# A change to a kernel

A Trainium2 kernel in raw Bass. Each change is traced through the code before it is run; then its result is given, and at the end why.

## The inputs

From the reference program:

~~~python
D_MODEL = 1024
BATCH = 1
SEQ = 1024
DEPTH = 1
GRID_W = 64
CTX_LEN = 256
HEAD_DIM = 64
A_HEADS = 8
A_KV_HEADS = 2
A_WINDOW = 128
A_BLOCK = 128
B_HEADS = 8
NA_MAX_KH = 8
NA_KW = 16
NA_ROW_BLOCK = 2
A_WIDTH = A_HEADS * HEAD_DIM
A_KV_WIDTH = A_KV_HEADS * HEAD_DIM
B_WIDTH = B_HEADS * HEAD_DIM
MIX_WIDTH = A_WIDTH + B_WIDTH
IN_COLS = A_WIDTH + 2 * A_KV_WIDTH + 3 * B_WIDTH
FFN_HIDDEN = -(-8 * D_MODEL // (3 * 256)) * 256
N_MOD = 6
ROPE_BASE = 10000.0
EPS = 1e-6
CHUNK = 64
N_MIXERS = 4
GLA_HEADS = 4
GLA_DK = (D_MODEL // 2) // GLA_HEADS
GLA_DV = D_MODEL // GLA_HEADS
GLA_GATE_RANK = 16
GLA_TAU = 16.0
GLA_IN = 2 * GLA_HEADS * GLA_DK + 2 * GLA_HEADS * GLA_DV + GLA_GATE_RANK
POOL_WINDOWS = (2, 4, 8, 16)
POOL_GROUPS = len(POOL_WINDOWS)
POOL_GW = D_MODEL // POOL_GROUPS
SSD_DINNER = 2 * D_MODEL
SSD_HEADDIM = 64
SSD_HEADS = SSD_DINNER // SSD_HEADDIM
SSD_GROUPS = 4
SSD_HPG = SSD_HEADS // SSD_GROUPS
SSD_STATE = 128
SSD_CONV = 4
SB_HEADS = 16
def setup_inputs(seed=0):
    out = dict(first_inputs(seed))
    for name, value in second_inputs(seed + 1).items():
        if name != "x":
            out[name + "_2"] = value
    return out
def setup_inputs(seed=0):
    import zlib
    import numpy as np
    out = dict(_drawn_inputs(seed))
    spreads = {}
    factors = {'norm1_g': 3.813,
     'qn_a': 8.0,
     'kn_a': 8.0,
     'sink_a': 8.0,
     'qn_b': 8.0,
     'kn_b': 8.0,
     'rpb_b': 8.0,
     'on_a': 3.027,
     'on_b': 3.03,
     'ffn_norm_w_2': 4.519,
     'final_norm_w_2': 2.851,
     'gla_norm_w_2': 5.305,
     'ffn_conv_b_2': 4.504}
    for name, (base, spread) in spreads.items():
        noise = np.random.default_rng([zlib.crc32(name.encode()), seed]).standard_normal(out[name].shape)
        drawn = base * np.exp(spread * noise) if base else spread * noise
        out[name] = __import__('jax').numpy.asarray(drawn.astype(out[name].dtype))
    for name, factor in factors.items():
        out[name] = (out[name] * factor).astype(out[name].dtype)
    return out
~~~

## The kernel

This version passes the check below. Parts that the changes do not touch are left out, as marked.

~~~python
from contextlib import ExitStack
import numpy as np
import concourse.bass as bass
from concourse import mybir
F = mybir.dt.float32
R = mybir.dt.float32r
BF = mybir.dt.bfloat16
ALU = mybir.AluOpType
ACT = mybir.ActivationFunctionType
AX = mybir.AxisListType.X
KB = 1024
BIG = 1.0e30
C_ID, C_ONE, C_BLK, C_PERM, C_SUF, C_DV, C_ML, C_MR = [128 * i for i in range(8)]
C_IND = 1024
C_EPS = 1026
C_N = 1032
V_BMOD, V_N1, V_QA, V_KA, V_QB, V_KB, V_ONA, V_ONB = 0, 48, 56, 57, 58, 59, 60, 64
V_N2, V_MIX, V_FFN, V_FIN, V_GLN, V_CW, V_CB = 68, 76, 84, 92, 100, 108, 240
V_N = 288
M_MOD, M_CMOD, M_G1, M_GC, M_QA, M_QB, M_G2, M_RAW = 0, 48, 64, 72, 80, 81, 82, 96
M_N = 144
DNG = [5, 5, 4, 4, 4]
NH = 22
def slab_plan():
    plan = [("mod", m) for m in range(16)]
    plan += [("in", m) for m in range(18)]
    plan += [("out", m) for m in range(8)]
    def ffn(gu, dn):
        out, h = [], 0
        order = ffn_order()
        for kind, a in order:
            if kind == "gu":
                out += [(gu + "g", a), (gu + "u", a)]
            else:
                out += [(dn, a * 8 + m) for m in range(8)]
        return out
# ... lines 37 to 40 left out
    plan += ffn("f2", "d2")
    return plan
def ffn_order():
    order, done, start = [], 0, 0
    for g, n in enumerate(DNG):
        while done < min(start + n + 1, NH):
            order.append(("gu", done))
            done += 1
        order.append(("dn", g))
        start += n
    return order
def exp_and_ln():
    return lambda e: None
def activation(*a, **k):
    return lambda e: e.activation(*a, **k)
def matmul(*a, **k):
    return lambda e: e.matmul(*a, **k)
def memset(*a, **k):
    return lambda e: e.memset(*a, **k)
def reciprocal(*a, **k):
    return lambda e: e.reciprocal(*a, **k)
def scalar_tensor_tensor(*a, **k):
    return lambda e: e.scalar_tensor_tensor(*a, **k)
def tensor_copy(*a, **k):
    return lambda e: e.tensor_copy(*a, **k)
def tensor_reduce(*a, **k):
    return lambda e: e.tensor_reduce(*a, **k)
def tensor_scalar(*a, **k):
    return lambda e: e.tensor_scalar(*a, **k)
def tensor_tensor(*a, **k):
    return lambda e: e.tensor_tensor(*a, **k)
def tensor_tensor_reduce(*a, **k):
    return lambda e: e.tensor_tensor_reduce(*a, **k)
def transpose(*a, **k):
    return lambda e: e.transpose(*a, **k)
def build(nc, T, out):
    B0 = 16512
    names = {}
    def at(name, off, shape, dt):
        return nc.alloc_sbuf_tensor_at(name, shape, dt, offset=off)
# ... lines 81 to 97 left out
    A_RAW, A_W = o, o + 12 * KB
# ... lines 99 to 101 left out
    AH = o
    hh = at("hh", o, [128, 8, 1024], R); o += 32 * KB
    hl = at("hl", o, [128, 8, 1024], R); o += 32 * KB
    U = o
    with ExitStack() as ctx:
        sem = lambda n: ctx.enter_context(nc.semaphore(n))
        S = [ctx.enter_context(nc.psum_tensor(f"S{i}", [128, 1024], F)) for i in range(3)]
        M = [ctx.enter_context(nc.psum_tensor(f"M{i}", [128, 512], F)) for i in range(2)]
        class Queue:
            def __init__(self, name):
                self.name, self.sem, self.n, self.items, self.seen = name, sem("s_" + name), 0, [], {}
            def wait(self, *toks):
                for s, v in toks:
                    if self.seen.get(s.name, 0) < v:
                        self.seen[s.name] = v
                        self.items.append(lambda e, s=s, v=v: e.wait_ge(s, v))
            def run(self, f, *toks):
                self.wait(*toks)
                self.items.append(f)
            def op(self, f, *toks):
                self.wait(*toks)
                self.n += 1
                self.items.append(lambda e: f(e).then_inc(self.sem, 1))
                return (self.sem, self.n)
        pe, act, dve, pool, sp = (Queue(n) for n in ("pe", "act", "dve", "pool", "sp"))
        def load(s, n, dst, src, *toks):
            sp.run(lambda e: e.dma_start(dst, src).then_inc(s, 16), *toks)
            return (s, 16 * n)
        class Ring:
            def __init__(self, n):
                self.n, self.i, self.readers, self.held = n, 0, [()] * n, None
            def take(self):
                if self.i % self.n == self.held:
                    self.i += 1
                k = self.i % self.n
                self.i += 1
                return k, self.readers[k]
        slots = Ring(3)
        mslot = Ring(2)
        plan = slab_plan()
        s_raw = [sem(f"s_raw{i}") for i in range(3)]
        raw_free, w_free = {}, {}
        loaded, split = {}, {}
        cur = {"load": 0, "split": 0, "w": 0}
        raw_gate, w_gate = [], []
        def src_of(kind, m):
            if kind == "raw":
                return T["w_modT"][m], 1024
            if kind == "mod":
                return T["w_mod0"][m], 1024
            if kind in ("d1", "d2"):
                g = m // 8
                k0, k = sum(DNG[:g]), DNG[g]
                return T["w_" + kind][m % 8][:, 128 * k0:128 * (k0 + k)], 128 * k
            return T["w_" + kind][m], 1024
        def load_slab():
            i = cur["load"]
            if i >= (len(plan) if raw_gate else 34):
                return
            cur["load"] += 1
            src, n = src_of(*plan[i])
            j = i % 3
            loaded[i] = load(s_raw[j], i // 3 + 1, raw[:, j, 0:n], src, *(raw_free[i - 3] if i >= 3 else ()), *raw_gate)
        def split_slab():
            i = cur["split"]
            if i >= len(plan):
                return
            cur["split"] += 1
            if plan[i][0] in ("mod", "raw"):
                return
            n, j, k = src_of(*plan[i])[1], i % 3, cur["w"] % 2
            free = w_free.get(cur["w"] - 2, ()) + tuple(w_gate)
            cur["w"] += 1
            h = wh[:, k, :, :].rearrange("p a b -> p (a b)")[:, 0:n]
            l = wl[:, k, :, :].rearrange("p a b -> p (a b)")[:, 0:n]
            r = raw[:, j, 0:n]
            a = act.op(activation(h, r, ACT.Copy), loaded[i], *free)
            b = pool.op(tensor_tensor(l, r, h.bitcast(F), ALU.subtract), a, loaded[i], *free)
            raw_free[i] = (a, b)
            split[i] = (k, cur["w"] - 1, (a, b))
            load_slab()
        at_slab = {"i": 0, "hold": 34}
        def next_slab(kind, ahead=2):
            i = at_slab["i"]
            at_slab["i"] += 1
            assert plan[i][0] == kind, (plan[i], kind)
            if i >= at_slab["hold"]:
                at_slab["hold"] = len(plan)
            while cur["split"] < min(i + ahead, at_slab["hold"]):
                split_slab()
            return split[i]
        class Product:
            def __init__(self, kind, kt, mm, hi, lo, toks, ctx_act=None, ahead=2):
                self.k_, self.w_i, wt = next_slab(kind, ahead)
                self.kt, self.mm, self.hi, self.lo, self.toks, self.cx = kt, mm, hi, lo, toks, ctx_act
                self.j, free = slots.take()
                pe.wait(*wt, *free)
                if ctx_act is not None:
                    self.jc, cfree = mslot.take()
                    pe.wait(*cfree)
            def step(self, k, count=False):
                kt, mm, j = self.kt, self.mm, self.j
                pe.wait(*self.toks[k])
                wk, vk = wh[:, self.k_, k, 0:mm], wl[:, self.k_, k, 0:mm]
                for n, (w, x) in enumerate(((wk, self.hi), (wk, self.lo), (vk, self.hi))):
                    st_, en = k == 0 and n == 0, k == kt - 1 and n == 2
                    fs = [matmul(S[j][0:mm, c:c + 512], w, x[:, k, c:c + 512], start=st_, stop=en) for c in (0, 512)]
                    if self.cx is not None:
                        fs.append(matmul(M[self.jc][0:mm, 0:256], w, self.cx[n % 2][:, k, :], start=st_, stop=en))
                    for f in fs[:-1]:
                        pe.run(f)
                    if en or (count and n == 2):
                        self.tok = pe.op(fs[-1])
                    else:
                        pe.run(fs[-1])
                if k == kt - 1:
                    w_free[self.w_i] = (self.tok,)
                return (pe.sem, pe.n)
        def gemm(kind, kt, mm, hi, lo, toks, fill=(), done=None, ctx_act=None):
            p = Product(kind, kt, mm, hi, lo, toks, ctx_act)
            fill = list(fill)
            for k in range(kt):
                t = p.step(k, done is not None)
                if done is not None:
                    done.append(t)
                if fill:
                    f = fill.pop(0)
                    if f is not None:
                        f()
            return (p.j, p.tok) if ctx_act is None else (p.j, p.jc, p.tok)
        def gemm_pair(kinds, mms, hi, lo, toks, ctx_act=None):
            a = Product(kinds[0], 8, mms[0], hi, lo, toks, ctx_act)
            b = Product(kinds[1], 8, mms[1], hi, lo, toks, ctx_act, ahead=1)
            for k in range(4):
                a.step(k)
                b.step(k)
            for k in range(4, 8):
                a.step(k)
            while cur["split"] < at_slab["i"] + 1:
                split_slab()
            for k in range(4, 8):
                b.step(k)
            if ctx_act is not None:
                return (a.j, a.jc, a.tok), (b.j, b.jc, b.tok)
            return (a.j, a.tok), (b.j, b.tok)
        def all_of(toks):
            return tuple(x for t in toks for x in t)
        s_c = sem("s_c")
        load(s_c, 1, cst[:, :], T["cst"])
        load(s_c, 2, vec[:, :], T["vec"])
        t_c = load(s_c, 3, csl[:, :], T["cc"])
        ID = cst[:, C_ID:C_ID + 128]
        EPS = cst[:, C_EPS:C_EPS + 1]
        hch = at("hch", U, [128, 8, 256], R)
        hcl = at("hcl", U + 8 * KB, [128, 8, 256], R)
        P_QB, P_KA, P_KB, P_V = U, U + 16 * KB, U + 21 * KB, U + 41 * KB
        P_QA, P_CS = U + 66 * KB, U + 82 * KB
        P_SQ, P_RS, P_RP, P_VT = U + 90 * KB, U + 95 * KB, U + 100 * KB, U + 100 * KB
# ... lines 260 to 264 left out
        cs = at("cs", P_CS, [128, 2, 1024], F)
        sq = at("sq", P_SQ, [128, 1280], F)
        rs = at("rs", P_RS, [128, 1280], F)
        rp = at("rp", P_RP, [128, 1024], F)
# ... lines 269 to 285 left out
        j, _ = slots.take()
        jc, _ = mslot.take()
        for k in range(8):
            a, free = xqr.take()
            t = act.op(activation(xq[:, a, :], xw[:, k, :], ACT.Square), t_xw[k], *free)
            pe.wait(t, t_c)
            for c, d in ((0, S[j][:, 0:512]), (512, S[j][:, 512:1024]), (1024, M[jc][:, 0:256])):
                f = (matmul(
                    d, cst[:, C_ONE:C_ONE + 128], xq[:, a, c:c + min(512, 1280 - c)], start=k == 0, stop=k == 7))
                if c == 1024:
                    t_ms = pe.op(f)
# ... lines 297 to 300 left out
        act.op(activation(rs[:, 0:1024], S[j][:, :], ACT.Ln, bias=EPS), t_ms)
        t = act.op(activation(rs[:, 1024:1280], M[jc][:, 0:256], ACT.Ln, bias=EPS))
        slots.readers[j] = mslot.readers[jc] = (t,)
        t_rs = act.op(activation(rs[:, :], rs[:, :], ACT.Exp, scale=-0.5), t)
        t_xr = []
# ... lines 306 to 309 left out
        pe.wait(t_sil, *mfree)
        for m in range(16):
            while cur["split"] <= m:
                split_slab()
            for k in range(8):
                f = (matmul(
                    M[jm][:, 2 * m:2 * m + 2], raw[:, m % 3, 128 * k:128 * k + 128], csl[:, 2 * k:2 * k + 2],
                    start=k == 0, stop=k == 7))
                pe.wait(loaded[m])
                if k == 7:
                    t = pe.op(f)
                else:
                    pe.run(f)
            raw_free[m] = (t,)
            load_slab()
        at_slab["i"] = 16
        mp = M[jm][:, 0:32].rearrange("p (m c) -> p c m", c=2)
        t1 = dve.op(tensor_tensor(mv[:, M_MOD:M_MOD + 16], mp[:, 0, :], vec[:, V_BMOD:V_BMOD + 16], ALU.add), t)
        t2 = dve.op(tensor_tensor(mv[:, M_CMOD:M_CMOD + 16], mp[:, 1, :], vec[:, V_BMOD:V_BMOD + 16], ALU.add))
        mslot.readers[jm] = (t1, t2)
        t1 = dve.op(scalar_tensor_tensor(mv[:, M_G1:M_G1 + 8], mv[:, M_MOD + 8:M_MOD + 16], 1.0,
                                                     vec[:, V_N1:V_N1 + 8], ALU.add, ALU.mult), t2)
        t_g = dve.op(scalar_tensor_tensor(mv[:, M_GC:M_GC + 8], mv[:, M_CMOD + 8:M_CMOD + 16], 1.0,
                                                      vec[:, V_N1:V_N1 + 8], ALU.add, ALU.mult), t1)
        t_h = []
        for k in range(8):
            xk = xw[:, k, :]
            ta = act.op(activation(xk[:, 0:1024], xk[:, 0:1024], ACT.Identity,
                        bias=mv[:, M_MOD + k:M_MOD + k + 1], scale=mv[:, M_G1 + k:M_G1 + k + 1]), t_g, t_xr[k])
            tb = act.op(activation(xk[:, 1024:1280], xk[:, 1024:1280], ACT.Identity,
                        bias=mv[:, M_CMOD + k:M_CMOD + k + 1], scale=mv[:, M_GC + k:M_GC + k + 1]))
            dve.op(tensor_copy(hh[:, k, :], xk[:, 0:1024]), tb)
            tc_ = dve.op(tensor_copy(hch[:, k, :], xk[:, 1024:1280]))
            td = (pool if k % 2 else dve).op(tensor_tensor(hl[:, k, :], xk[:, 0:1024], hh[:, k, :].bitcast(F), ALU.subtract), tc_, tb)
            te = dve.op(tensor_tensor(hcl[:, k, :], xk[:, 1024:1280], hch[:, k, :].bitcast(F), ALU.subtract), tc_)
            t_h.append((te, td))
        units = [("k", ka[:, :], vec[:, V_KA:V_KA + 1], True)]
        units += [("k", kb[:, m, :], vec[:, V_KB:V_KB + 1], False) for m in range(4)]
        units += [("v", m, None, False) for m in range(5)]
        units += [("q", qa[:, m, :], mv[:, M_QA:M_QA + 1], True) for m in range(4)]
        units += [("q", qb[:, m, :], mv[:, M_QB:M_QB + 1], False) for m in range(4)]
        t_ready = {}
        free_sq, free_vt, free_rp = [()], [()], [()]
        st = {}
        def stage0(u):
            kind, dst, g, rope = units[u]
            cx = kind != "q"
            if u == 0:
                st["pair"] = gemm_pair(("in", "in"), (128, 128), hh, hl, t_h, ctx_act=(hch, hcl))
            if u < 2:
                j, jc, t = st["pair"][u]
            elif cx:
                j, jc, t = gemm("in", 8, 128, hh, hl, t_h, ctx_act=(hch, hcl))
            else:
                j, t = gemm("in", 8, 128, hh, hl, t_h)
                jc = None
            w = 1280 if cx else 1024
            if kind == "v":
                d = (sq if dst % 2 else vt)[:, :]
                dve.wait(*free_vt[0], *free_rp[0], *free_sq[0])
            else:
                d = dst
            if u == len(units) - 4:
                st["ctx_done"] = t
            tt = dve.op(tensor_copy(d[:, 0:1024], S[j][:, :]), t)
            slots.readers[j] = (tt,)
            if cx:
                tt = dve.op(tensor_copy(d[:, 1024:1280], M[jc][:, 0:256]))
                mslot.readers[jc] = (tt,)
            st[u] = tt
        def stage1(u):
            kind, dst, g, rope = units[u]
            j, free = slots.take()
            cx = kind != "q"
            if cx:
                jc, cfree = mslot.take()
                pe.wait(*cfree)
            pe.wait(*free)
            if kind == "v":
                pe.wait(st[u])
                src = sq if dst % 2 else vt
                for i in range(10):
                    d = S[j][:, 128 * i:128 * i + 128] if i < 8 else M[jc][:, 128 * (i - 8):128 * (i - 7)]
                    f = transpose(d, src[:, 128 * i:128 * i + 128], ID)
                    if i == 9:
                        t = pe.op(f)
                    else:
                        pe.run(f)
                if dst % 2:
                    free_sq[0] = (t,)
                else:
                    free_vt[0] = (t,)
                c = 128 * dst
                act.op(activation(vv[:, 0:8, c:c + 128], S[j][:, :].rearrange("p (a b) -> p a b", b=128), ACT.Copy), t)
                tt = act.op(activation(vv[:, 8:10, c:c + 128], M[jc][:, 0:256].rearrange("p (a b) -> p a b", b=128), ACT.Copy))
                slots.readers[j] = mslot.readers[jc] = (tt,)
                t_ready[u] = (tt,)
                return
            w = 1280 if cx else 1024
            t = act.op(activation(sq[:, 0:w], dst[:, 0:w], ACT.Square), st[u], *free_sq[0])
            pe.wait(t)
            blk = cst[:, C_BLK:C_BLK + 128]
            pe.run(matmul(S[j][:, 0:512], blk, sq[:, 0:512], start=True, stop=True))
            f = matmul(S[j][:, 512:1024], blk, sq[:, 512:1024], start=True, stop=True)
            if cx:
                pe.run(f)
                t = pe.op(matmul(M[jc][:, 0:256], blk, sq[:, 1024:1280], start=True, stop=True))
            else:
                t = pe.op(f)
            free_sq[0] = (t,)
            w = 1280 if cx else 1024
            tt = act.op(activation(rs[:, 0:1024], S[j][:, :], ACT.Ln, bias=EPS), t, *st.get("rs_free", ()))
            slots.readers[j] = (tt,)
            if cx:
                tt = act.op(activation(rs[:, 1024:1280], M[jc][:, 0:256], ACT.Ln, bias=EPS))
                mslot.readers[jc] = (tt,)
            tt = act.op(activation(rs[:, 0:w], rs[:, 0:w], ACT.Exp, scale=-0.5), tt)
            tt = dve.op(scalar_tensor_tensor(dst[:, 0:w], dst[:, 0:w], g, rs[:, 0:w], ALU.mult, ALU.mult), tt, t_qg, st[u])
            st["rs_free"] = (tt,)
            st[u, "n"] = tt
            t_ready[u] = (tt,)
        def stage2(u):
            kind, dst, g, rope = units[u]
            if not rope:
                return
            j, free = slots.take()
            pe.wait(st[u, "n"], *free)
            pm = cst[:, C_PERM:C_PERM + 128]
            pe.run(matmul(S[j][:, 0:512], pm, dst[:, 0:512], start=True, stop=True))
            t = pe.op(matmul(S[j][:, 512:1024], pm, dst[:, 512:1024], start=True, stop=True))
            ta = dve.op(tensor_tensor(rp[:, :], S[j][:, :], cs[:, 1, :], ALU.mult), t, t_cs, *free_rp[0], *free_vt[0])
            slots.readers[j] = (ta,)
            tb = pool.op(tensor_tensor(dst[:, 0:1024], dst[:, 0:1024], cs[:, 0, :], ALU.mult), t, t_cs, st[u, "n"])
            tb = pool.op(tensor_tensor(dst[:, 0:1024], dst[:, 0:1024], rp[:, :], ALU.add), ta, tb)
            free_rp[0] = (tb,)
            t_ready[u] = (tb,)
        nu = len(units)
        for s in range(nu + 2):
            if s < nu:
                stage0(s)
            if 1 <= s <= nu:
                stage1(s - 1)
            if s >= 2:
                stage2(s - 2)
        pp = at("pp", AH, [128, 3, 896], F)
        pth = at("pth", AH + 11 * KB, [128, 2, 7, 128], R)
        ptl = at("ptl", AH + 18 * KB, [128, 2, 7, 128], R)
        qs = at("qs", AH + 25 * KB, [128, 2, 1024], R)
        qx = at("qx", AH + 33 * KB, [128, 1024], R)
        kh = at("kh", AH + 41 * KB, [128, 2, 1280], R)
        kl = at("kl", AH + 51 * KB, [128, 2, 1280], R)
        ohl = at("ohl", AH + 61 * KB, [128, 2, 4, 64], F)
        vh = at("vh", U + 98 * KB, [128, 2, 10, 128], R)
        bt = at("bt", A_RAW, [128, 2, 1472], F)
        cb = at("cb", A_W, [128, 1024], F)
        mr = at("mr", A_W + 4 * KB, [128, 3, 1024], F)
        oa = at("oa", P_CS, [128, 8, 512], F)
        ob = at("ob", P_QA, [128, 8, 512], F)
        p1 = (st[nu - 1], *st["rs_free"], *free_sq[0], *free_vt[0], *free_rp[0])
        t_cb = load(sem("s_cb"), 1, cb[:, :], T["c_row"].to_broadcast([128, 1024]), *p1)
        t_sk = load(sem("s_sk"), 1, snk[:, 0:8], T["sink"].to_broadcast([128, 8]))
# ... lines 471 to 475 left out
        def mod_load(n):
            if n < 32:
                st["mr", n] = load(s_mr[n % 3], n // 3 + 1, mr[:, n % 3, :], T["w_modT"][n], *p1,
                                   *mr_free.get(n - 3, ()))
        def mod_col(n, half):
            r, c = slice(512 * half, 512 * half + 512), mv[:, M_RAW + 16 + n:M_RAW + 17 + n]
            t = dve.op(tensor_tensor_reduce(mr[:, n % 3, r], mr[:, n % 3, r], cb[:, r], 1.0, c if half else 0.0,
                       ALU.mult, ALU.add, c), st["mr", n], t_cbs)
            if half:
                mr_free[n] = (t,)
                t_mods.append(t)
                mod_load(n + 3)
        s_bt = [sem("s_bt0"), sem("s_bt1")]
        bt_free, t_bt = {}, {}
        def bias_table(h):
            t_bt[h] = load(s_bt[h % 2], h // 2 + 1, bt[:, h % 2, :], T["bias"][h], *p1, *bt_free.get(h - 2, ()))
        def bias_neg(h):
            t_bt[h] = act.op(activation(bt[:, h % 2, :], bt[:, h % 2, :], ACT.Copy, scale=-1.0), t_bt[h])
# ... lines 494 to 502 left out
        for n, (kind, h, p) in enumerate(heads):
            for b in range(8):
                if kind == "a":
                    b0, b1 = max(b - 1, 0), min(b + 1, 7)
                    items.append((n, kind, h, p, b, 128 * b0, 128 * (b1 - b0 + 1)))
                else:
# ... lines 509 to 518 left out
        def halves(n):
            return slice(64 * (n % 2), 64 * (n % 2) + 64), slice(64 - 64 * (n % 2), 128 - 64 * (n % 2))
        def prep_head(n):
# ... lines 522 to 527 left out
            ta = act.op(activation(qs[own, z, :], src[own, :], ACT.Copy), *t_ready[u], *p1, *free)
            lo = dve if first else pool
            tb = lo.op(tensor_tensor(qx[own, :], src[own, :], qs[own, z, :].bitcast(F), ALU.subtract),
                       ta, *t_ready[u], *p1, *free, (pool.sem, pool.n))
            n_hd[z] += 1
            t = load(s_hd[z], n_hd[z], qs[other, z, :].bitcast(F), qx[own, :].bitcast(F), tb)
            if n < 2 or kind == "b":
                k, u = (ka[:, :], 0) if kind == "a" else (kb[:, p - 4, :], p - 3)
                ta = act.op(activation(kh[own, z, :], k[own, :], ACT.Copy), *t_ready[u], *p1, *free)
                tb = lo.op(tensor_tensor(kl[own, z, :], k[own, :], kh[own, z, :].bitcast(F), ALU.subtract),
                           ta, *t_ready[u], *p1, *free, (pool.sem, pool.n))
                load(s_hd[z], n_hd[z] + 1, kh[other, z, :].bitcast(F), kh[own, z, :].bitcast(F), ta)
# ... lines 540 to 544 left out
        def keep_warm(n):
            bk, free = ptr.take()
            pe.wait(t_msk, *free)
            for _ in range(n):
                t = pe.op(matmul(banks[bk], idb[:, :], mlb[:, :].unsqueeze(1).to_broadcast([128, 4, 128]), start=True, stop=True))
            ptr.readers[bk] = (t,)
        def prep_v(n):
            z = n % 2
            c = 64 * n if n < 2 else 128 + 64 * (n - 8)
            u = 5 if n < 2 else 6 + (n - 8) // 2
            free = v_rd.get(z, ())
            v = vv[:, :, c:c + 64]
            h_, l_ = vh[:, z, :, 0:64], vh[:, z, :, 64:128]
            ta = act.op(activation(h_, v, ACT.Copy), *t_ready[u], *p1, *free)
            tb = pool.op(tensor_tensor(l_, v, h_.bitcast(F), ALU.subtract), ta, *t_ready[u], *p1, *free)
            t_vh[z, n >= 8] = (ta, tb)
        def qk(i):
            n, kind, h, p, b, k0, L = items[i]
            s_, free = srd.take()
            D = S[s_]
            z = n % 2
            Q = qs[:, z, 128 * b:128 * b + 128]
            pe.wait(*t_qk[n], t_msk, *free)
            w = 256 + L
            parts = [(0, 256, 1024, None)]
            n1 = min(256, L)
            if kind == "a":
                m = (256, mlb) if b > 0 else (384, mrb)
# ... lines 573 to 594 left out
            if kind == "a":
                t = dve.op(tensor_reduce(nm, D[:, 0:w], AX, ALU.min), t, *old)
                t = dve.op(tensor_scalar(nm, nm, snk[:, 8 + h:9 + h], None, ALU.min), t, t_snk)
            else:
                bc = bcol[b]
                t = dve.op(tensor_reduce(nm, D[:, 0:256], AX, ALU.min), t, *old)
                t = dve.op(tensor_tensor_reduce(D[:, 256:w], D[:, 256:w], bt[:, h % 2, bc:bc + L], 1.0, nm,
                           ALU.add, ALU.min, nm), t, t_bt[h])
                bt_free[h] = (t,)
            it[i] = (s_, w, t, col, old)
        def ex(i):
            s_, w, t, col, old = it[i]
            D, nm = S[s_], nmx[:, col:col + 1]
            pk, pfree = pring.take()
            t = act.op(activation(pp[:, pk, 0:w], D[:, 0:w], ACT.Exp, bias=nm, scale=-1.0,
                       accum_out=den[:, col:col + 1]), t, *pfree, *old)
            srd.readers[s_] = (t,)
            it[i] = (pk, t)
        def tr(i):
# ... lines 614 to 617 left out
            tk, tfree = ptring.take()
            toks = []
            for half in range(2):
                tiles = list(range(4 * half, min(4 * half + 4, nt)))
                if not tiles:
                    continue
# ... lines 624 to 632 left out
                pring.readers[pk] = (tp,)
                src = banks[bk][:, 0:128 * len(tiles)]
                H, Lo = (y[:, tk, 4 * half:4 * half + len(tiles), :].rearrange("p a b -> p (a b)") for y in (pth, ptl))
                ta = act.op(activation(H, src, ACT.Copy), tp, *tfree)
                tb = dve.op(tensor_tensor(Lo, src, H.bitcast(F), ALU.subtract), tp, ta, *tfree)
                toks += [ta, tb]
                ptr.readers[bk] = (ta, tb)
            it[i, "t"] = (tk, toks, nt)
        def av(i):
            n, kind, h, p, b, k0, L = items[i]
            tk, toks, nt = it[i, "t"]
            ok = b // 4
            pe.wait(*toks)
            if b % 4 == 0:
                pe.wait(*o_free[ok], *t_vh[n % 2, kind == "b"])
            tiles = [8, 9] + [k0 // 128 + x for x in range(nt - 2)]
            O = M[ok][:, 128 * (b % 4):128 * (b % 4) + 128]
            for x, v in enumerate(tiles):
                V = vh[:, n % 2, v, :]
# ... lines 652 to 659 left out
            if b % 4 == 3:
                c = 8 * (n % 4) + 4 * ok
                dst = (oa if kind == "a" else ob)[:, 4 * ok:4 * ok + 4, 64 * h:64 * h + 64]
                dc = den[:, c:c + 4]
                if kind == "a":
# ... lines 665 to 670 left out
                O4 = M[ok][:, :].rearrange("p (a b) -> p a b", b=128)
                ta = dve.op(tensor_tensor(dst, O4[:, :, 0:64], R4, ALU.mult), t, r, *p1)
                tb = dve.op(tensor_tensor(ohl[:, ok, :, :], O4[:, :, 64:128], R4, ALU.mult), *it.get(("ohl", ok), ()))
                o_free[ok] = (tb,)
                tb = pool.op(tensor_tensor(dst, dst, ohl[:, ok, :, :], ALU.add), ta, tb)
                it["ohl", ok] = (tb,)
                for x in range(4):
# ... lines 678 to 689 left out
        NI = len(items)
# ... lines 691 to 704 left out
                keep_warm(8)
            if 1 <= i <= NI:
                tr(i - 1)
            if i < NI:
                ex(i)
            if i >= 2:
                av(i - 2)
            if i % 2 == 1 and i < 128:
                mod_col(i // 4, i // 2 % 2)
            if i == NI - 1:
                raw_extra = bt_free[6] + bt_free[7]
        raw_gate.extend(raw_extra)
        w_gate.extend([t_mods[-1], t_cbs])
        for _ in range(3):
            load_slab()
        t = dve.op(tensor_tensor(mv[:, M_MOD + 16:M_MOD + 48], mv[:, M_RAW + 16:M_RAW + 48],
                   vec[:, V_BMOD + 16:V_BMOD + 48], ALU.add), t_mods[-1])
        t_mod = dve.op(scalar_tensor_tensor(mv[:, M_G2:M_G2 + 8], mv[:, M_MOD + 32:M_MOD + 40], 1.0,
                       vec[:, V_N2:V_N2 + 8], ALU.add, ALU.mult), t)
        xt = at("xt", U, [128, 8, 1024], F)
        x2 = at("x2", U + 32 * KB, [128, 1024], F)
        sqt = at("sqt", U + 36 * KB, [128, 2, 1024], F)
        rs2 = at("rs2", U + 44 * KB, [128, 1024], F)
        tt_ = at("tt_", U + 48 * KB, [128, 3, 1024], F)
        s_xt = [sem(f"s_xt{i}") for i in range(8)]
        att_done = (it["b", "o"], (pe.sem, pe.n))
        t_xt = [(load(s_xt[k], 1, xt[:, k, :], T["xT"][k][:, 0:1024], *att_done),) for k in range(8)]
        osq = at("osq", U + 32 * KB, [128, 512], F)
        slots.readers = [srd.readers[0], srd.readers[1], ptr.readers[0] + ptr.readers[1]]
        mslot.readers = [o_free[0], o_free[1]]
        for n, buf in enumerate((oa, ob)):
            for b in range(8):
                c = 8 * n + b
                t = act.op(activation(osq[:, :], buf[:, b, :], ACT.Square,
                           accum_out=oss[:, c:c + 1]), it["ab"[n], "o"], *att_done, (act.sem, act.n))
        t = act.op(activation(ors[:, :], oss[:, :], ACT.Ln, bias=EPS, scale=1.0 / 512), t)
# ... lines 741 to 747 left out
        t_h = [[] for _ in range(8)]
        for n, buf in enumerate((oa, ob)):
            for f_ in range(4):
# ... lines 751 to 761 left out
                g = vec[:, V_ONA + k:V_ONA + k + 1]
                ta = act.op(activation(hh[:, k, :], S[j][:, :], ACT.Copy, scale=g), t, *att_done)
                tb = dve.op(scalar_tensor_tensor(hl[:, k, :], S[j][:, :], g,
                            hh[:, k, :].bitcast(F), ALU.mult, ALU.subtract), ta, *att_done)
                slots.readers[j] = (ta, tb)
                t_h[k] = (ta, tb)
        sqr = Ring(2)
        x2s = {"tok": (), "free": ()}
        def square(k, tok, X):
            a, free = sqr.take()
            if k == 6:
                act.run(exp_and_ln())
            t = act.op(activation(sqt[:, a, :], X[:, k, :], ACT.Square), *tok, *free, *x2s.get("ovl", ()))
            if k == 0:
                t = pool.op(tensor_copy(x2[:, :], sqt[:, a, :]), t, *x2s["free"])
            elif k < 7:
                t = pool.op(tensor_tensor(x2[:, :], x2[:, :], sqt[:, a, :], ALU.add), t, *x2s["tok"])
            else:
                x2s["last"] = (a, t)
            sqr.readers[a] = (t,)
            if k < 7:
                x2s["tok"] = (t,)
        def rstd(dst, free_dst=()):
            j, free = slots.take()
            one = cst[:, C_ONE:C_ONE + 128]
            a, t7 = x2s["last"]
            pe.wait(*free, *x2s["tok"])
            for c in (0, 512):
                pe.run(matmul(S[j][:, c:c + 512], one, x2[:, c:c + 512], start=True, stop=False))
            t = [pe.op(matmul(S[j][:, c:c + 512], one, sqt[:, a, c:c + 512], start=False, stop=True), t7)
                 for c in (0, 512)]
            x2s["free"] = sqr.readers[a] = (t[1],)
            for i, c in enumerate((0, 512)):
                t[i] = act.op(activation(dst[:, c:c + 512], S[j][:, c:c + 512], ACT.Ln, bias=EPS), t[i], *free_dst)
            slots.readers[j] = (t[1],)
            return act.op(activation(dst[:, :], dst[:, :], ACT.Exp, scale=-0.5), t[1])
        ttr = Ring(3)
        def normed(G, SH, toks):
            while cur["split"] < at_slab["i"] + 2:
                split_slab()
            t_rs = rstd(rs2)
            out_, ys = [], {}
            def first(k):
                a, free = ttr.take()
                y = tt_[:, a, :]
                t = dve.op(scalar_tensor_tensor(y, xt[:, k, :], G[:, k:k + 1], rs2[:, :], ALU.mult, ALU.mult),
                           t_rs, *toks[k], *free)
                s = None if SH is None else SH[:, k:k + 1]
                if s is not None and k % 2:
                    t = act.op(activation(y, y, ACT.Identity, bias=s), t)
                if s is None or k % 2:
                    ta = act.op(activation(hh[:, k, :], y, ACT.Copy), t)
                else:
                    ta = act.op(activation(hh[:, k, :], y, ACT.Identity, bias=s), t)
                ys[k] = (a, y, s, ta)
            first(0)
            for k in range(8):
                if k < 7:
                    first(k + 1)
                a, y, s, ta = ys[k]
                h = hh[:, k, :].bitcast(F)
                if s is None or k % 2:
                    tb = (pool if k % 2 else dve).op(tensor_tensor(hl[:, k, :], y, h, ALU.subtract), ta)
                else:
                    tb = dve.op(scalar_tensor_tensor(hl[:, k, :], y, s, h, ALU.add, ALU.subtract), ta)
                ttr.readers[a] = (tb,)
                out_.append((ta, tb))
            return out_
        def residual(k, j, t, gate, sq_last):
            f = (scalar_tensor_tensor(xt[:, k, :], S[j][:, :], gate, xt[:, k, :], ALU.mult, ALU.add)) \
                if gate is not None else (tensor_tensor(xt[:, k, :], S[j][:, :], xt[:, k, :], ALU.add))
            t = dve.op(f, t, t_mod, *t_xt[k])
            slots.readers[j] = (t,)
            t_xt[k] = (t,)
            if sq_last:
                square(k, (t,), xt)
        x2s["ovl"] = tuple(t_on)
        sqr.readers = [(t_or,)] * 2
        for m in range(8):
            j, t = gemm("out", 8, 128, hh, hl, t_h)
            residual(m, j, t, mv[:, M_MOD + 16 + m:M_MOD + 17 + m], True)
        fh = at("fh", U + 60 * KB, [128, 6, 1024], R)
# ... lines 844 to 848 left out
        def emit_hidden(j_, y, ty, r, ring_k):
            q = j_ % 6
            ta = dve.op(tensor_copy(fh[:, q, :], y), ty, *hid_free.get(j_ - 6, ()))
            tb = pool.op(tensor_tensor(fl[:, q, :], y, fh[:, q, :].bitcast(F), ALU.subtract), ty, ta)
            hid[j_] = (ta, tb)
            return tb
        def down(kind, g, gate, final):
            k0, n = sum(DNG[:g]), DNG[g]
            for m in range(8):
                k_, w_i, wt = next_slab(kind)
                j, free = slots.take()
                pe.wait(*wt, *free)
                for k in range(n):
                    q = (k0 + k) % 6
                    pe.wait(*hid[k0 + k])
                    for i_, (w, x) in enumerate(((wh, fh), (wh, fl), (wl, fh))):
                        stt, en = k == 0 and i_ == 0, k == n - 1 and i_ == 2
                        for c in (0, 512):
                            f = (matmul(
                                S[j][:, c:c + 512], w[:, k_, k, :], x[:, q, c:c + 512], start=stt, stop=en))
                            if en and c:
                                t = pe.op(f)
                            else:
                                pe.run(f)
                w_free[w_i] = (t,)
                gt = gate[:, m:m + 1] if gate is not None else None
                residual(m, j, t, gt, final)
            for k in range(n):
                hid_free[k0 + k] = (t,)
        t_h = normed(mv[:, M_G2:M_G2 + 8], mv[:, M_MOD + 24:M_MOD + 32], t_xt)
        sgr, prr = Ring(2), Ring(2)
        sgr.readers = prr.readers = None
        sgr.readers, prr.readers = [all_of(t_h)] * 2, [all_of(t_h)] * 2
        x2s["ovl"] = ()
        for kind, a in ffn_order():
            if kind == "gu":
                if a == 0:
                    (jg, tg), up = gemm_pair(("f1g", "f1u"), (128, 128), hh, hl, t_h)
                else:
                    jg, tg = gemm("f1g", 8, 128, hh, hl, t_h)
                s_, free = sgr.take()
                p_, pfree = prr.take()
                t = act.op(activation(sg[:, s_, :], S[jg][:, :], ACT.Silu), tg, *free)
                slots.readers[jg] = (t,)
                ju, tu = up if a == 0 else gemm("f1u", 8, 128, hh, hl, t_h)
                t = dve.op(tensor_tensor(pr[:, p_, :], sg[:, s_, :], S[ju][:, :], ALU.mult), t, tu, *pfree)
                slots.readers[ju] = (t,)
# ... lines 896 to 898 left out
            else:
                down("d1", a, mv[:, M_MOD + 40:M_MOD + 48], a == len(DNG) - 1)
        ttr.readers = [prr.readers[0] + prr.readers[1] + sgr.readers[0] + sgr.readers[1]] * 3
        s_sp = sem("s_spill")
# ... lines 903 to 905 left out
        t_h = normed(vec[:, V_MIX:V_MIX + 8], None, t_xt)
# ... lines 907 to 921 left out
        t_gl1 = dve.op(memset(glr[:, :], 1.0), *ffn_done)
        (j, t), gv0 = gemm_pair(("gl", "gv"), (16, 128), hh, hl, t_h)
        t_glr = dve.op(tensor_copy(glr[0:16, :], S[j][0:16, :]), t, t_gl1)
        slots.readers[j] = (t_glr,)
# ... lines 926 to 930 left out
        def decay_a(i):
            t = pe.op(matmul(Z, glr[0:17, 128 * i:128 * i + 128], wg2[0:17, :], start=True, stop=True),
                      t_glr, t_w2, *dec["z"])
            g = ge[:, 0, :]
            ta = act.op(activation(g, Z, ACT.Abs), t, *dec["g"])
            ta = act.op(activation(g, g, ACT.Exp, scale=-1.0), ta)
            ta = act.op(activation(g, g, ACT.Ln, bias=1.0), ta)
            tb = dve.op(scalar_tensor_tensor(gz[:, 0, :], Z, 0.0, g, ALU.min, ALU.subtract), ta, t, *dec["g"])
            dec["z"] = dec["t"] = (tb,)
        def decay_b(i):
# ... lines 941 to 953 left out
        def decay(i):
            return [None, lambda: decay_a(i), None, None, None, None, lambda: decay_b(i)]
        g2r = Ring(2)
        pend = []
# ... lines 958 to 979 left out
        for n in range(12):
            kind, m = ("gv", n) if n < 8 else ("gk", n - 8)
            j, t = gv0 if n == 0 else gemm(kind, 8, 128, hh, hl, t_h, fill=decay(n - 1) if n < 9 else ())
            a, free = g2r.take()
            t = dve.op(tensor_copy(gt2[:, a, :], S[j][:, :]), t, *free, *ffn_done)
            slots.readers[j] = (t,)
            pend.append((kind, m, a, t))
            if n == 8:
# ... lines 988 to 990 left out
                slots.held = None
            if len(pend) > 1:
                g_fin(pend.pop(0))
        kvr = Ring(2)
        kvr.readers = [mslot.readers[0], mslot.readers[1]]
# ... lines 996 to 998 left out
        def kv(h, c):
# ... lines 1000 to 1007 left out
            else:
                q = (s - 1) % 8
                t = dve.op(scalar_tensor_tensor(gst[:, s, :], gst[:, q, :], ege[:, h, c:c + 1], M[b][:, 0:256],
                           ALU.mult, ALU.add), t, t_ege, *sfree, st["gs"])
            st["gs"] = t
            kvr.readers[b] = (t,)
            lag.append((h, c, s, t))
# ... lines 1015 to 1037 left out
        def scan_step(h, c):
            kv(h, c)
            if len(lag) > 2:
                oo()
        def head_squares(h, t):
            for d in range(2):
                ta = act.op(activation(gsq[:, d, :], go_[:, d, :], ACT.Square), t, *free_gsq[0])
            st["hs"] = pool.op(tensor_tensor(gsq[:, 0, :], gsq[:, 0, :], gsq[:, 1, :], ALU.add), ta)
        def head_norm(h):
            j, free = slots.take()
            pe.wait(*free, st["hs"])
            pe.run(matmul(S[j][:, 0:512], cst[:, C_DV:C_DV + 128], gsq[:, 0, 0:512], start=True, stop=True))
            t = pe.op(matmul(S[j][:, 512:1024], cst[:, C_DV:C_DV + 128], gsq[:, 0, 512:1024], start=True, stop=True))
# ... lines 1051 to 1055 left out
            O = vo[:, h, :, :].rearrange("p a b -> p (a b)")
# ... lines 1057 to 1062 left out
        def scan_fill(x):
            if not 0 <= x <= 9:
                return ()
            h, half = x // 2, x % 2
            steps = [lambda c=c: scan_step(h, 8 * half + c) for c in range(8)] if x < 8 else \
                [lambda: (oo() if lag else None)] * 3 + [None] * 5
            if half == 0 and h > 0:
                inner = steps[7]
                steps[7] = lambda: ((inner() if inner else None), head_norm(h - 1))
            return steps
# ... lines 1073 to 1089 left out
        t_h = []
# ... lines 1091 to 1106 left out
        t_h = normed(vec[:, V_FFN:V_FFN + 8], None, t_xt)
# ... lines 1108 to 1118 left out
        def conv(j, t, buf, which, n):
            a, free = ubr.take()
            x = buf[:, 0, :]
            t0 = act.op(activation(ub[:, a, 2:1026], S[j][:, :], ACT.Copy), t, *free)
            w = [vec[:, V_CW + 44 * i + n:V_CW + 44 * i + n + 1] for i in range(3)]
            t1 = act.op(activation(x, S[j][:, :], ACT.Identity, scale=w[2], bias=vec[:, V_CB + n:V_CB + n + 1]),
                        *tring[which])
            slots.readers[j] = (t1,)
            t2 = dve.op(scalar_tensor_tensor(x, ub[:, a, 1:1025], w[1], x, ALU.mult, ALU.add), t0, t1)
            t3 = dve.op(scalar_tensor_tensor(x, ub[:, a, 0:1024], w[0], x, ALU.mult, ALU.add), t2)
            ubr.readers[a] = (t3,)
            return t3
        for kind, a in ffn_order():
# ... lines 1132 to 1158 left out
        def _(e):
            for f in pe.items:
                f(e)
        @block.scalar
        def _(e):
            for f in act.items:
                f(e)
        @block.vector
        def _(e):
            for f in dve.items:
                f(e)
        @block.gpsimd
        def _(e):
            for f in pool.items:
                f(e)
        @block.sync
        def _(e):
            for f in sp.items:
                f(e)
# ... lines 1178 to 1219 left out
def cols(v):
    return np.ascontiguousarray(v).reshape(-1, 128).T
def slabs(w):
    k, m = w.shape
    return np.ascontiguousarray(w.reshape(k // 128, 128, m // 128, 128).transpose(2, 1, 0, 3)).reshape(m // 128, 128, k)
def layout(i):
    f = np.float32
    A = {}
# ... lines 1228 to 1276 left out
def kernel(**inputs):
# ... lines 1278 to 1281 left out
    T = {}
    for name, a in arrays.items():
        T[name] = nc.dram_tensor(f"in_{name}", a.shape, mybir.dt.from_np(a.dtype), kind="ExternalInput").ap()
    T["spill"] = nc.dram_tensor("spill", (8, 128, 1024), F).ap()
    out = nc.dram_tensor("out_0", (8, 128, 1024), F, kind="ExternalOutput").ap()
# ... lines 1287 to 1291 left out
~~~

## The check

Each version is built for the chip and then run in the instruction-level simulator with its race detector on. The run must end, and the outputs must be finite and agree with the reference within bounds. A version can fail by a data race, a semaphore race, a deadlock, NaN or inf, wrong values, a read of memory that it has not written, or a refusal by the build. The simulator fills memory that was never written with NaN and refuses most reads of bytes that still belong to an earlier tile.

## Change 1, to the kernel above

~~~diff
--- before.py
+++ after.py
@@ -180,19 +180,22 @@
             raw_free[i] = (a, b)
             split[i] = (k, cur["w"] - 1, (a, b))
             load_slab()
-        at_slab = {"i": 0, "hold": 34}
-        def next_slab(kind, ahead=2):
+        at_slab = {"i": 0, "done": 0, "hold": 34}
+        def split_ahead():
+            while cur["split"] < min(at_slab["done"] + 2, at_slab["hold"]):
+                split_slab()
+        def next_slab(kind):
             i = at_slab["i"]
             at_slab["i"] += 1
             assert plan[i][0] == kind, (plan[i], kind)
-            if i >= at_slab["hold"]:
-                at_slab["hold"] = len(plan)
-            while cur["split"] < min(i + ahead, at_slab["hold"]):
-                split_slab()
             return split[i]
+        def slab_done(w_i, tok):
+            w_free[w_i] = (tok,)
+            at_slab["done"] += 1
+            split_ahead()
         class Product:
-            def __init__(self, kind, kt, mm, hi, lo, toks, ctx_act=None, ahead=2):
-                self.k_, self.w_i, wt = next_slab(kind, ahead)
+            def __init__(self, kind, kt, mm, hi, lo, toks, ctx_act=None):
+                self.k_, self.w_i, wt = next_slab(kind)
                 self.kt, self.mm, self.hi, self.lo, self.toks, self.cx = kt, mm, hi, lo, toks, ctx_act
                 self.j, free = slots.take()
                 pe.wait(*wt, *free)
@@ -215,7 +218,7 @@
                     else:
                         pe.run(fs[-1])
                 if k == kt - 1:
-                    w_free[self.w_i] = (self.tok,)
+                    slab_done(self.w_i, self.tok)
                 return (pe.sem, pe.n)
         def gemm(kind, kt, mm, hi, lo, toks, fill=(), done=None, ctx_act=None):
             p = Product(kind, kt, mm, hi, lo, toks, ctx_act)
@@ -231,14 +234,12 @@
             return (p.j, p.tok) if ctx_act is None else (p.j, p.jc, p.tok)
         def gemm_pair(kinds, mms, hi, lo, toks, ctx_act=None):
             a = Product(kinds[0], 8, mms[0], hi, lo, toks, ctx_act)
-            b = Product(kinds[1], 8, mms[1], hi, lo, toks, ctx_act, ahead=1)
+            b = Product(kinds[1], 8, mms[1], hi, lo, toks, ctx_act)
             for k in range(4):
                 a.step(k)
                 b.step(k)
             for k in range(4, 8):
                 a.step(k)
-            while cur["split"] < at_slab["i"] + 1:
-                split_slab()
             for k in range(4, 8):
                 b.step(k)
             if ctx_act is not None:
@@ -322,7 +323,8 @@
                     pe.run(f)
             raw_free[m] = (t,)
             load_slab()
-        at_slab["i"] = 16
+        at_slab["i"] = at_slab["done"] = 16
+        split_ahead()
         mp = M[jm][:, 0:32].rearrange("p (m c) -> p c m", c=2)
         t1 = dve.op(tensor_tensor(mv[:, M_MOD:M_MOD + 16], mp[:, 0, :], vec[:, V_BMOD:V_BMOD + 16], ALU.add), t)
         t2 = dve.op(tensor_tensor(mv[:, M_CMOD:M_CMOD + 16], mp[:, 1, :], vec[:, V_BMOD:V_BMOD + 16], ALU.add))
@@ -349,6 +351,7 @@
         units += [("q", qa[:, m, :], mv[:, M_QA:M_QA + 1], True) for m in range(4)]
         units += [("q", qb[:, m, :], mv[:, M_QB:M_QB + 1], False) for m in range(4)]
         t_ready = {}
+        sq_of = {}
         free_sq, free_vt, free_rp = [()], [()], [()]
         st = {}
         def stage0(u):
@@ -377,6 +380,8 @@
                 tt = dve.op(tensor_copy(d[:, 1024:1280], M[jc][:, 0:256]))
                 mslot.readers[jc] = (tt,)
             st[u] = tt
+            if kind != "v":
+                sq_of[u] = act.op(activation(sq[:, 0:w], dst[:, 0:w], ACT.Square), tt, *free_sq[0])
         def stage1(u):
             kind, dst, g, rope = units[u]
             j, free = slots.take()
@@ -405,9 +410,7 @@
                 slots.readers[j] = mslot.readers[jc] = (tt,)
                 t_ready[u] = (tt,)
                 return
-            w = 1280 if cx else 1024
-            t = act.op(activation(sq[:, 0:w], dst[:, 0:w], ACT.Square), st[u], *free_sq[0])
-            pe.wait(t)
+            pe.wait(sq_of.pop(u))
             blk = cst[:, C_BLK:C_BLK + 128]
             pe.run(matmul(S[j][:, 0:512], blk, sq[:, 0:512], start=True, stop=True))
             f = matmul(S[j][:, 512:1024], blk, sq[:, 512:1024], start=True, stop=True)
@@ -717,6 +720,8 @@
         w_gate.extend([t_mods[-1], t_cbs])
         for _ in range(3):
             load_slab()
+        at_slab["hold"] = len(plan)
+        split_ahead()
         t = dve.op(tensor_tensor(mv[:, M_MOD + 16:M_MOD + 48], mv[:, M_RAW + 16:M_RAW + 48],
                    vec[:, V_BMOD + 16:V_BMOD + 48], ALU.add), t_mods[-1])
         t_mod = dve.op(scalar_tensor_tensor(mv[:, M_G2:M_G2 + 8], mv[:, M_MOD + 32:M_MOD + 40], 1.0,
@@ -797,8 +802,6 @@
             return act.op(activation(dst[:, :], dst[:, :], ACT.Exp, scale=-0.5), t[1])
         ttr = Ring(3)
         def normed(G, SH, toks):
-            while cur["split"] < at_slab["i"] + 2:
-                split_slab()
             t_rs = rstd(rs2)
             out_, ys = [], {}
             def first(k):
@@ -870,7 +873,7 @@
                                 t = pe.op(f)
                             else:
                                 pe.run(f)
-                w_free[w_i] = (t,)
+                slab_done(w_i, t)
                 gt = gate[:, m:m + 1] if gate is not None else None
                 residual(m, j, t, gt, final)
             for k in range(n):
~~~

### Trace

1. The hunks, in order.
- `at_slab` gains `"done"`. `split_ahead` and `slab_done` appear, and `next_slab` loses its splitting loop. Touched: `wh`/`wl` slots k = w % 2, `raw` slots i % 3, `w_free`.
- `Product.step` ends with `slab_done(self.w_i, self.tok)`.
- `gemm_pair` loses `ahead=1` and the mid-pair split loop.
- After the mod loop, `done` = 16 and `split_ahead()` runs.
- `sq_of = {}` is new. `stage0` issues the Square into `sq` for every non-"v" unit, and `stage1` only waits on its token.
- After attention, `hold` = len(plan) and `split_ahead()` runs.
- `normed` loses its split loop.
- `down` calls `slab_done(w_i, t)`.

2. Slab bookkeeping, first trips. The mod loop runs `while cur["split"] <= m`, so `cur["split"]` is 16 at its end. `split_ahead` then runs to min(18, 34): slabs 16 and 17, with w = 0 and 1 in slots 0 and 1. Their `w_free.get(-2)` and `w_free.get(-1)` are empty, as suits a first use. Does the load side keep up? Each mod trip calls `load_slab()` once after setting `raw_free[m]`, and split 16 needs `loaded[16]`. Sixteen trips plus the initial loads reach it as before. The initial loads are on left-out lines that the diff does not alter.

3. The pair at u = 0 takes `split[16]` and `split[17]`, both present. After `a.step(7)`, `w_free[0]` holds a's token and `done` = 17, so slab 18 is split (w = 2, slot 0) with `free` = `w_free[0]`. Product b reads slot 1 only, so slot 0 is safe to overwrite. After `b.step(7)`, `done` = 18 and slab 19 (w = 3) waits on `w_free[1]`. The next gemm takes `split[18]`. In general, the split of w happens when w-2 has just stored its token, so no `get` silently returns an empty tuple.

4. A middle and a last trip. At the end of slab 31, `done` = 32 and min(34, 34) splits slab 33. The ends of slabs 32 and 33 add nothing because of `hold` = 34. During attention, `cb` and `mr` sit at `A_W` and `bt` at `A_RAW`. The new post-attention `split_ahead()` comes after `w_gate.extend(...)`, `raw_gate.extend(...)` and three `load_slab()` calls, which load 34, 35 and 36. It splits 34 and 35 with `w_free[16]`, `w_free[17]` and both gate tokens. Near the end, min(done + 2, len(plan)) stops at the plan's length. The "f1" pair starts at `done` = 42 with 42 and 43 already split, so the loops removed from `normed` and `gemm_pair` leave no missing key on the printed paths. Slab handling closes with `slab_done` storing the token before it splits.

5. Can the earlier splits deadlock? A split's ACT copy waits on its load and on a PE token that is already in the PE list. Those matmuls wait on earlier splits and activations only. The pool subtraction waits on that ACT copy. Every wait points to an instruction listed earlier, so there is no cycle.

6. Operand legality. The moved Square reads `dst` in SBUF and writes `sq` in SBUF, fp32, on ScalarE. `w` is assigned earlier in `stage0` as 1280 or 1024. `sq_of.pop(u)` finds its key for every non-"v" unit. The builder has nothing new to refuse here.

7. Buffer `sq`: it is one tile, `sq = at("sq", P_SQ, [128, 1280], F)`, with no slot index. The loop is `stage0(s)`, then `stage1(s - 1)`, then `stage2(s - 2)`. Formerly the Square of u and the `blk` matmuls of u were both in `stage1(u)`, so the next Square saw `free_sq[0]` set by the previous matmuls. Does that still hold?

8. s = 0: `stage0(0)` emits the pair gemm, the DVE copies into `ka`, and Square(0) into `sq` with `free_sq[0]` = (). No `stage1` runs.
s = 1: `stage0(1)` emits the DVE copies into `kb[:, 0, :]`, then Square(1) into `sq[:, 0:1280]`, waiting on st[1] and on `*free_sq[0]`, which is still (). Only then does `stage1(0)` emit `pe.wait(sq_of.pop(0))` and the three `blk` matmuls reading `sq`, and set `free_sq[0]` to their token.

9. Does anything order the unit 0 matmuls before Square(1)? The waits of Square(1) are the DVE copy of unit 1, whose PE ancestor is `b.tok` of the pair. The `blk` matmuls stand after `b` in the PE queue, so that token says nothing of them. ACT's own order gives only Square(0) before Square(1). In the other direction, PE waits only for Square(0)'s ACT count. The Trainium skill (The Big Picture) states that engines have their own instruction streams and synchronise only through semaphores. Here no semaphore stands between the matmuls' read and Square(1)'s write over the same 1280 columns.

10. A later trip, s = 3. `free_sq[0]` holds the unit 1 matmul token, set at s = 2. Square(3) waits on that and on copy 3, while the unit 2 matmuls are emitted afterwards in `stage1(2)`. The same hole is one unit wide. It recurs for units 1 to 4 and, among the "q" units, 11 to 17.

11. The "v" units. v with m = 1 is u = 6 and copies into `sq` on DVE after `dve.wait(..., *free_sq[0])`. By then `stage1(4)` has run at s = 5, so the unit 4 matmuls are covered. Unit 8 (m = 3) is read by transposes in `stage1(8)` at s = 9, and Square(10) at s = 10 waits on them. These boundaries close. Only adjacent non-"v" units conflict.

12. Could the values alone be the first sign? If Square(1) lands before or during the matmuls, unit 0 is normalised with unit 1's squares, which would give wrong numbers. That depends on timing: Square(1) also waits for a DVE copy of 1280 columns. The missing order holds on every schedule, and the race detector watches for it.

13. Forecast, by rank. The slab rework appears sound on its printed lines. Hoisting Square into `stage0` while `sq` stays single-buffered leaves the ACT write of unit u+1 unordered with the PE read of unit u, first at units 0 and 1. The expected first failure is a data race on `sq` in SBUF, with wrong values only a possible consequence.

Verdict before the run: it fails with a data race (chance of passing: 3 in 100).

### Result

The version failed with a data race.

~~~text
RaceCondition: Single-core race (core 0)
WRITE(sq_77) without proper synchronization with prior op WRITE(sq_77) which is Activation instruction #36, but this WRITE is only synchronized with Activation instructions through #33.
Prior Instruction I-14638 : ACT Activation wait:S[s_dve]>=40 out=[dt.float32@sq_77_set:[[1280, 128], [1, 1280]]] in=[dt.float32@ka_72_set:[[1280, 128], [1, 1280]], 0, 1, 0] func=ActivationFunctionType.Square  update:S[s_act]++1
Current Instruction I-14640 : ACT Activation wait:S[s_dve]>=42 out=[dt.float32@sq_77_set:[[1280, 128], [1, 1280]]] in=[dt.float32@kb_73_set:[[5120, 128], [1, 1280]], 0, 1, 0] func=ActivationFunctionType.Square  update:S[s_act]++1
~~~

## Trying a fix

Step 8 found it. Prior I-14638, ACT #36, is Square(0): it waits for s_dve 40 and reads ka. Current I-14640 is Square(1): it waits for s_dve 42, reads kb, and is synchronized only through #33. The empty free_sq[0] leaves both conflicts on sq open, this write pair included.

~~~diff
--- before.py
+++ after.py
@@ -381,6 +381,9 @@
                 mslot.readers[jc] = (tt,)
             st[u] = tt
+        def stage_sq(u):
+            kind, dst = units[u][:2]
             if kind != "v":
-                sq_of[u] = act.op(activation(sq[:, 0:w], dst[:, 0:w], ACT.Square), tt, *free_sq[0])
+                w = 1024 if kind == "q" else 1280
+                sq_of[u] = act.op(activation(sq[:, 0:w], dst[:, 0:w], ACT.Square), st[u], *free_sq[0])
         def stage1(u):
             kind, dst, g, rope = units[u]
@@ -453,4 +456,6 @@
             if 1 <= s <= nu:
                 stage1(s - 1)
+            if s < nu:
+                stage_sq(s)
             if s >= 2:
                 stage2(s - 2)
~~~

Square(u) stays ahead of the product of unit u+1, but now follows stage1(u-1), so free_sq[0] holds the matmuls that read unit u-1's squares. PE waited for that Square before them, which closes both orders without another 5 KiB buffer. The odd v units still wait on free_sq. All waits name earlier entries. The main risk is a later fault of the earlier slab splits, hidden so far, on left-out lines. Chance of passing: 88 in 100.

The patched version passed the check.

The run confirms that placing the Square after `stage1(s - 1)` closes the race on `sq`; the patched version was not run on a chip. It cures the fault for the check and keeps a hoist, but gives up placing Square(u) ahead of `stage1(u - 1)`. "Square(u) stays ahead of the product of unit u+1" is false for u = 0: the pair issues unit 1's product first. The left-out lines were not read, so whether they hid a later fault was left to the run.

## Why change 1 failed

The rule is the check's: a second write to the same SBUF bytes by the same engine needs a wait that covers the first or an explicit drain between them, and queue order does not count.

In the kernel before the change both Squares stood in `stage1`. Unit 0's matmuls waited for Square(0), their token went into `free_sq[0]`, and Square(1) waited on it. The same missing token left unit 0's matmul read unordered with Square(1), but the message does not name that pair.

On a chip. This kernel was not run on a chip.

The trace in hindsight. Steps 8 and 9 decided it. Step 9 is false where it says "ACT's own order gives only Square(0) before Square(1)": the check grants no such order, and exactly this pair is reported. Step 13 therefore names the wrong first pair in "unordered with the PE read of unit u"; the reported pair is two ACT writes of `sq`. The order that step 13 misses is indeed missing, and between two engines only a semaphore could give it. Step 5 is false where it says that the matmuls wait "on earlier splits and activations only": they also wait on DVE and Pool tokens through `t_h`, and on the tokens of the readers of their PSUM slot. On the printed lines these too name earlier entries, so its conclusion stands. The `done` and `split_ahead` bookkeeping stays in the patched version, which passed, so the check found nothing against steps 2 to 5. Step 2 rested on initial loads in left-out lines.

To carry over, for the check. When a producer into a single-slot buffer is hoisted ahead of the previous unit's consumer in a software pipeline, check on the first two trips what the free token holds when the second write is issued. Count two writes by one engine to the same SBUF bytes as a pair that needs a covering wait or an explicit drain in this check.
